# A change to a kernel

A Trainium2 kernel in raw Bass. Each change is traced through the code before it is run; then its result is given, and at the end why.

## The inputs

From the reference program:

~~~python
D_MODEL = 2048
BATCH = 1
SEQ = 256
DEPTH = 1
N_MIXERS = 3
HEAD_DIM = 64
N_HEADS = D_MODEL // HEAD_DIM
BRANCH = N_HEADS * HEAD_DIM
N_KV_A = N_HEADS // 8
KV_A = N_KV_A * HEAD_DIM
WINDOW = 128
BLOCK = 128
NORM_EPS = 1e-6
NEG = -1e30
A_COLS = BRANCH + 2 * KV_A + BRANCH
B_COLS = 4 * BRANCH
C_COLS = 4 * BRANCH + N_HEADS
HEAD_DIM_2 = 128
MOBA_HEADS = 8
MOBA_BLOCK = 256
MOBA_TOPK = 3
DSA_HEADS = 8
IDX_HEADS = 16
IDX_DIM = 64
DSA_TOPK_MAX = 256
D_FF = 4 * D_MODEL
ROPE_THETA = 10000.0
Q_CHUNK = 32
RMS_EPS = 1e-6
MOBA_W = MOBA_HEADS * HEAD_DIM_2
DSA_W = DSA_HEADS * HEAD_DIM_2
IN_SIZES = (3 * MOBA_W, 3 * DSA_W, IDX_HEADS * IDX_DIM, IDX_DIM, IDX_HEADS, D_MODEL, D_MODEL)
D_IN = 3 * MOBA_W + 3 * DSA_W + IDX_HEADS * IDX_DIM + IDX_DIM + IDX_HEADS + 2 * D_MODEL
_drawn_inputs = setup_inputs
def setup_inputs(seed=0):
    out = dict(first_inputs(seed))
    for name, value in second_inputs(seed + 1).items():
        if name != "x":
            out[name + "_2"] = value
    return out
def setup_inputs(seed=0):
    import zlib
    import numpy as np
    out = dict(_drawn_inputs(seed))
    spreads = {}
    factors = {'g_post': 2.715,
     'g_pre_mix_2': 2.948,
     'g_post_mix_2': 65.128,
     'g_pre_ffn_2': 69.134,
     'g_post_ffn_2': 120.921}
    for name, (base, spread) in spreads.items():
        noise = np.random.default_rng([zlib.crc32(name.encode()), seed]).standard_normal(out[name].shape)
        drawn = base * np.exp(spread * noise) if base else spread * noise
        out[name] = __import__('jax').numpy.asarray(drawn.astype(out[name].dtype))
    for name, factor in factors.items():
        out[name] = (out[name] * factor).astype(out[name].dtype)
    return out
~~~

## The kernel

This version passes the check below. Parts that the changes do not touch are left out, as marked.

~~~python
from contextlib import ExitStack
import numpy as np
import concourse.bass as bass
from concourse import mybir
F32 = mybir.dt.float32
F32R = mybir.dt.float32r
ALU = mybir.AluOpType
ACT = mybir.ActivationFunctionType
AX = mybir.AxisListType
P = 128
D = 2048
SEQ = 256
T = SEQ // P
KT = D // P
CH = 512
KG = 2
# ... lines 17 to 21 left out
UPT = KT // KG
AHEAD = 3
# ... lines 24 to 27 left out
DH_A = 64
# ... lines 29 to 32 left out
MASK_W = P + SEQ
# ... lines 34 to 40 left out
COL_QI = 6 * W2
COL_KI = COL_QI + IDX_HEADS * IDX_DIM
KI_COLS = IDX_DIM + IDX_HEADS
COL_GA = COL_KI + KI_COLS
COL_GB = COL_GA + D
SCALE_A = DH_A ** -0.5
# ... lines 47 to 54 left out
TURN_QI, TURN_KI, TURN_QI_2, TURN_GRP, TURN_GATE, TURN_YAB, TURN_YAB_LAST = 13, 14, 15, 16, 28, 30, 39
TURN_WO, TURN_FF1, TURN_FF2, TURNS = 40, 44, 60, 76
# ... lines 57 to 105 left out
def two_block_kernel(nc, x_in, x_t_in, w_in_a, w_out_a, w_ada, w_in_2, w_moba, w_dsa, w_o, w_ff1, w_ff2,
                     b_ada, g_post, g_post_mix, g_post_ffn, sinks, vecs_in, consts_in, out):
    ctx = ExitStack()
    with ctx:
        def sb(name, shape, dt=F32, on=ctx):
            return on.enter_context(nc.sbuf_tensor(name, shape, dt))
        def sem(name):
            return ctx.enter_context(nc.semaphore(name))
# ... lines 114 to 127 left out
        pre_gain = sb("pre_gain", [P, KT])
        pre_shift = sb("pre_shift", [P, KT])
# ... lines 130 to 134 left out
        x_rstd = sb("x_rstd", [P, T])
# ... lines 136 to 161 left out
        with ExitStack() as a:
            sb("pad_o_gated_t", [P, KT, SEQ], on=a)
            y1 = sb("y1", [P, T, D], on=a)
            sq1 = sb("sq1", [P, CH], on=a)
        with ExitStack() as a:
# ... lines 167 to 184 left out
            with ExitStack() as a2:
                y_t = sb("y_t", [P, KT, SEQ], on=a2)
# ... lines 187 to 189 left out
        with ExitStack() as a:
            y2 = sb("y2", [P, T, D], on=a)
# ... lines 192 to 206 left out
        norm_tmp = post_gain[:, 0:2 * KG * SEQ].rearrange("p (b n) -> p b n", b=2)
# ... lines 208 to 212 left out
        banks = [ctx.enter_context(nc.psum_tensor(f"bank{n}", [P, CH], F32)) for n in range(8)]
        PAIR_A, PAIR_B = 0, 1
        pair = [banks[0:2], banks[2:4]]
        SCORES, TURNED, OUTS = 4, 6, 7
        def index_bank(h):
            return pair[PAIR_A][h % 2] if h // 2 % 2 == 0 else banks[SCORES + h % 2]
# ... lines 219 to 247 left out
        mod_ready = sem("mod_ready")
        gain_ready = sem("gain_ready")
        y_squared = sem("y_squared")
        y_last = sem("y_last")
        y_scaled = sem("y_scaled")
        y_stat = sem("y_stat")
        y_root = sem("y_root")
        x_new = sem("x_new")
# ... lines 256 to 265 stand in the diff
        h_lo_ready = sem("h_lo_ready")
        kv_tok = sem("kv_tok")
        k1_turned = sem("k1_turned")
        k1_ready = sem("k1_ready")
        q1_turned = sem("q1_turned")
        q1_t_ready = sem("q1_t_ready")
        kv_cur_ready = sem("kv_cur_ready")
        heads_cur = sem("heads_cur")
# ... lines 274 to 281 left out
        def out_half(step):
            return banks[OUTS][:, step % 2 * SEQ:step % 2 * SEQ + SEQ]
# ... lines 284 to 339 left out
        ADA_OUT = (range(4, 8), range(0, 8), range(0, 8))
        ADA_FF1 = (1, 3, 6)
        ADA_HEADS, ADA_HEADS_LAST, ADA_YAB = (0, 1, 3, 5, 6), (0, 1, 5, 6), (2, 4, 5, 7)
        ADA_TOP = (3, 7)
        ADA_YAB_LAST = (0, 2, 4, 5, 7)
        ADA_WO = ((0, 1, 4, 5, 7), (0, 2, 3, 5, 6), (0, 2, 3, 5, 6))
        ADA_OUT_UNITS = [(n, s) for n, slots in enumerate(ADA_OUT) for s in slots]
# ... lines 347 to 355 stand in the diff
        rest_bank = pair[PAIR_B][0]
        def gate_quarter(q):
            return acc_a[:, q * CH:(q + 1) * CH]
        X_STATS = (0, 3, 9)
        LAST_BANKS = [(t, half * KG + c) for t in range(T) for half in range(2) for c in range(KG)]
        w_a = w_in_a.rearrange("(k p) n -> p k n", p=P)
        w_oa = w_out_a.rearrange("(k p) n -> p k n", p=P)
# ... lines 363 to 397 left out
        def _(sp):
# ... lines 399 to 417 left out
            for s in range(FIRST_BY_K):
                for kk in range(KG):
                    k = KG * s + kk
                    if s == 0:
                        load_xt(k, k, 1)
                    elif kk == 0:
                        load_xt(s + 1, k, KG)
                    sp.dma_start(raw[:, s, kk * CH:(kk + 1) * CH], w_in_a[k * P:(k + 1) * P, D:D + CH])\
                        .then_inc(raw_loaded[s] if kk else first_loaded[s], 16)
            for s in range(FIRST_BY_K, UPT):
                load_xt(s + 1, KG * s, KG)
                load(TURN_KV, s, w_a[:, KG * s:KG * s + KG, D:D + CH], s < SLOTS)
# ... lines 430 to 445 left out
            for s in range(2 * UPT):
                k = KG * (s // 2)
                col, cols = (COL_QI + CH, CH) if s % 2 else (COL_KI, KI_COLS)
# ... lines 449 to 527 left out
        def _(pool):
            def clear_acc(acc):
                pool.memset(acc[:, :], 0.0).then_inc(acc_zero, 1)
            def start_acc(acc, part, n):
                pool.wait_ge(acc_zero, n + 1)
                pool.dma_start(acc[0:1, :], b_ada[:, part * D:(part + 1) * D]).then_inc(acc_init[n], 16)
# ... lines 534 to 581 left out
            pool.wait_ge(h_lo_ready, H_NORM0 + UPT)
# ... lines 583 to 587 left out
            pool.wait_ge(mod_ready, 2)
# ... lines 589 to 642 left out
            pool.wait_ge(mod_ready, 4)
            init_acc(acc_a, GT2, 5)
            pool.wait_ge(h_lo_ready, H_NORM2 + UPT)
# ... lines 646 to 649 left out
        def _(act):
            def split(turn, s, first=False):
                turn, s = turn + s // UPT, s % UPT
                act.wait_ge(raw_loaded[s % SLOTS], (turn * (UPT // SLOTS) + s // SLOTS + 1) * 16)
                if not first:
                    act.wait_ge(mm_done, unit_of(turn, s) - SLOTS + 1)
                act.activation(used(w_hi, turn, s), used(raw, turn, s), ACT.Copy).then_inc(hi_ready, 1)
# ... lines 657 to 661 left out
            def first_squares(t, c):
                act.wait_ge(x_loaded[c], 16)
                act.activation(y1[:, t, c * CH:(c + 1) * CH], x[:, t, c * CH:(c + 1) * CH], ACT.Square,
                               accum_out=x_sq_part[:, t, c:c + 1]).then_inc(x_squared, 1)
            def norm_root():
                act.wait_ge(x_stat, 2)
                act.activation(x_rstd[:, :], x_sq[:, :], ACT.Sqrt).then_inc(x_root, 1)
            def front_root(r):
                act.wait_ge(x_stat, X_STATS[r] + 2)
                act.activation(x_rstd[:, 0:1], x_sq[:, 0:1], ACT.Sqrt).then_inc(x_root, 1)
            def back_root(r):
                act.wait_ge(x_stat, X_STATS[r] + 5)
# ... lines 674 to 705 stand in the diff
            def first_norm(s):
                act.wait_ge(xt_loaded[s + 1], 16)
                for k in range(KG * s, KG * s + KG):
                    first_hi_of(k)
            def first_turn(turn):
                for s in range(FIRST_BY_K):
                    for kk in range(KG):
                        k = KG * s + kk
                        w = slice(kk * CH, (kk + 1) * CH)
                        act.wait_ge(xt_loaded[k if s == 0 else s + 1], 16)
                        first_hi_of(k)
                        if k == 0:
                            act.activation(cond[:, :], vecs[:, V_C:V_C + KT], ACT.Sigmoid).then_inc(cond_sig, 1)
                        act.wait_ge(raw_loaded[s] if kk else first_loaded[s], 16)
                        act.activation(w_hi[:, s, w], raw[:, s, w], ACT.Copy).then_inc(hi_ready if kk else first_hi, 1)
                for s in range(UPT):
# ... lines 722 to 724 left out
                    for t, c in SQUARES_AT.get(s, ()):
# ... lines 726 to 730 left out
            def round_sum(n, part, units):
                act.wait_ge(ada_done, units)
                if n >= 2:
                    act.wait_ge(sum_rows, n - 1)
                act.activation(sum_hi[:, n % 2, :], part, ACT.Copy).then_inc(sum_hi_ready, 1)
            def round_gate(n, q):
                round_sum(SUMS_GATE[n] + q, gate_quarter(q), GATE_UNITS[n])
            def y_roots(r, t, squares):
                act.wait_ge(y_stat, 2 * ((r - 1) * T + t) + 2)
                act.wait_ge(y_squared, squares)
                act.activation(y_rstd[:, t:t + 1], y_sq[:, t, CHUNKS - 1:CHUNKS], ACT.Sqrt, bias=y_var[:, t:t + 1],
                               scale=1.0 / D).then_inc(y_root, 1)
# ... lines 743 to 755 left out
            def round_h(src, s):
                act.activation(h_hi[:, KG * s:KG * s + KG, :], src[:, KG * s:KG * s + KG, :], ACT.Copy)\
                    .then_inc(h_hi_ready, 1)
            def round_y(s):
                act.activation(y_tokens_of(h_hi, s), y_blocks_of(s), ACT.Copy).then_inc(h_hi_ready, 1)
# ... lines 761 to 777 left out
            def keep_keys(t):
                if t == 0:
                    act.wait_ge(x_stat, 3)
                chunk_result(t, TURN_KV, 0)
                kv = pair[PAIR_A][t]
                act.activation(q1_tok[:, t, :].rearrange("p (h r d) -> p h r d", h=KV_A, r=2),
                               kv[:, 0:KV_COLS].rearrange("p (h d) -> p h d", h=KV_A).unsqueeze(2)
                               .to_broadcast([P, KV_A, 2, DH_A]), ACT.Copy, scale=x_rstd[:, t:t + 1]).then_inc(kv_tok, 1)
# ... lines 786 to 793 left out
            def turn_q1(i):
# ... lines 795 to 800 left out
                act.activation(k1_cur[:, :], k1_t[:, bass.ds(i, 1), :], ACT.Copy).then_inc(kv_cur_ready, 1)
                act.activation(v1_cur[:, :, :], v1[:, :, bass.ds(i * DH_A, DH_A)], ACT.Copy).then_inc(kv_cur_ready, 1)
            def bias(i, j):
# ... lines 804 to 806 left out
                act.activation(bias1[:, j % 2, :], dist8, ACT.Copy, scale=slope_cur[:, j:j + 1]).then_inc(bias_ready, 1)
            def attn1_exp(i, k):
# ... lines 809 to 811 left out
                act.activation(s1[:, k % 2, P:MASK_W], s1[:, k % 2, P:MASK_W], ACT.Exp, bias=neg_cur[:, k, 1:2],
                               scale=SCALE_A, accum_out=l_cur[:, k, 1:2]).then_inc(p1_ready, 1)
            def attn1_front(i, m):
                if 1 <= m <= PAIRS_A:
                    act.wait_ge(p1_turned, i * PAIRS_A + m + 1)
                    act.activation(p1_t_flat[:, 0:CH], banks[TURNED][:, :], ACT.Copy)
                    act.activation(p1_t_flat[:, CH:2 * MASK_W], out_half(m + 1), ACT.Copy).then_inc(p1_t_ready, 1)
                if m < PAIRS_A:
                    attn1_exp(i, 2 * m)
                if m >= 2:
                    act.wait_ge(o1_ready, i * PAIRS_A + m - 1)
                    act.activation(o_t[:, m - 2, :], out_half(m), ACT.Copy).then_inc(o1_kept, 1)
# ... lines 824 to 852 left out
            for s in range(UPT):
# ... lines 854 to 859 left out
                if s == 3:
                    act.wait_ge(ident_loaded, 16)
                    act.activation(ones_r[:, :], ones, ACT.Copy).then_inc(ones_ready, 1)
# ... lines 863 to 928 left out
            def attn2_exp(g, half):
                act.wait_ge(neg2_ready, g * 2 + half + 1)
                for k in (2 * half, 2 * half + 1):
                    act.activation(s2[:, k, 0:P], s2[:, k, 0:P], ACT.Exp, bias=m2[:, k, 0:1], scale=SCALE_2,
                                   accum_out=l2[:, k, 0:1])
                    act.activation(s2[:, k, P:MASK_W], s2[:, k, P:MASK_W], ACT.Exp, bias=m2[:, k, 1:2],
                                   scale=SCALE_2, accum_out=l2[:, k, 1:2]).then_inc(p2_ready, 1)
# ... lines 936 to 940 left out
            def group_rest(g, heads=None):
# ... lines 942 to 947 left out
                for t in range(T):
                    chunk_result(t, g * 3 + TURN_GRP + 2, g * 3 + TURN_GRP + 2)
                    act.activation(v2[:, t, :], pair[PAIR_B][t][:, :], ACT.Copy).then_inc(evicted[PAIR_B][t], 1)
# ... lines 951 to 1034 left out
            def round_f(c, b):
                act.wait_ge(f_loaded, c * (16 * QUADS) + 16 * QUADS)
                act.activation(tokens_of(h_hi, b), blocks_of(c), ACT.Copy).then_inc(f_hi_ready, 1)
# ... lines 1038 to 1044 left out
            relu(PAIR_B, 15, TURN_FF1 + 15)
# ... lines 1046 to 1057 left out
            for n, (t, c) in enumerate(LAST_BANKS):
                act.wait_ge(y_last, n + 1)
                act.wait_ge(y_squared, 4 * CHUNKS + n + 1)
                act.activation(f_tok[:, 0, :], banks[t * CHUNKS + c][:, :], ACT.Square, accum_out=y_sq[:, t, c:c + 1])\
                    .then_inc(y_squared, 1)
                if c == CHUNKS - 1:
                    act.wait_ge(y_squared, 4 * CHUNKS + n + 2)
                    act.wait_ge(y_stat, 4 * T + 2 * t + 2)
                    act.activation(y_rstd[:, t:t + 1], y_sq[:, t, c:c + 1], ACT.Sqrt, bias=y_var[:, t:t + 1],
                                   scale=1.0 / D).then_inc(y_root, 1)
        @block.vector
        def _(dve):
            def split(turn, s):
                turn, s = turn + s // UPT, s % UPT
                dve.wait_ge(hi_ready, unit_of(turn, s) + 1)
                dve.tensor_tensor(used(w_lo, turn, s), used(raw, turn, s), used(w_hi, turn, s).bitcast(F32),
                                  ALU.subtract).then_inc(lo_ready, 1)
            def add_ada(m, slot, acc, k, half, loads):
# ... lines 1076 to 1078 left out
                part = acc[:, half * (D // 2):(half + 1) * (D // 2)]
                dve.scalar_tensor_tensor(part, ada_slot(slot), cond[:, bass.ds(k, 1)], part, ALU.mult, ALU.add)\
# ... lines 1081 to 1085 left out
            def y_stats(r, t, squares):
                n = 2 * ((r - 1) * T + t)
                dve.wait_ge(y_squared, squares)
                dve.tensor_reduce(y_var[:, t:t + 1], y_sq[:, t, 0:CHUNKS - 1], AX.X, ALU.add).then_inc(y_stat, 1)
                dve.wait_ge(y_stat, n + 1)
                dve.tensor_scalar(y_var[:, t:t + 1], y_var[:, t:t + 1], 1.0 / D, EPS, ALU.mult, ALU.add)\
                    .then_inc(y_stat, 1)
            def add_residual(r, t, y):
# ... lines 1094 to 1097 left out
                for c in range(CHUNKS):
                    piece = x[:, t, c * CH:(c + 1) * CH]
                    dve.scalar_tensor_tensor(piece, y[:, t, c * CH:(c + 1) * CH], y_rstd[:, t:t + 1], piece,
                                             ALU.mult, ALU.add).then_inc(x_new, 1)
            def residual_turn(r, turn, p, uses, y):
# ... lines 1103 to 1105 left out
                    y_stats(r, t, (r * CHUNKS - 1) * T + 1)
                for t in range(T):
                    if t:
                        front_stats(r)
                    scale_y(p, t, (r * CHUNKS - 1) * T + t + 2, CHUNKS - 1, y)
                    for q in (PAIR_A, PAIR_B):
                        dve.wait_ge(evicted[q][t], uses[q])
                    add_residual(r, t, y)
# ... lines 1114 to 1120 stand in the diff
                dve.wait_ge(x_stat, 1)
                dve.tensor_scalar(x_sq[:, :], x_sq[:, :], 1.0 / D, EPS, ALU.mult, ALU.add).then_inc(x_stat, 1)
                dve.wait_ge(x_root, 1)
                dve.reciprocal(x_rstd[:, :], x_rstd[:, :]).then_inc(x_stat, 1)
            def mean_of(t, chunks, n):
                dve.tensor_reduce(x_sq[:, t:t + 1], x_sq_part[:, t, 0:chunks], AX.X, ALU.add).then_inc(x_stat, 1)
                dve.wait_ge(x_stat, n)
                dve.tensor_scalar(x_sq[:, t:t + 1], x_sq[:, t:t + 1], 1.0 / D, EPS, ALU.mult, ALU.add)\
                    .then_inc(x_stat, 1)
# ... lines 1130 to 1138 stand in the diff
            def back_stats(r, y):
                dve.wait_ge(x_root, 2 * r)
# ... lines 1141 to 1151 stand in the diff
                    dve.wait_ge(h_lo_ready, 2 * UPT * r + s - 1)
                for kk in range(KG):
# ... lines 1154 to 1160 stand in the diff
                    dve.tensor_tensor(h_lo[:, k, :], norm_tmp[:, 0, k * SEQ:(k + 1) * SEQ], h_hi[:, k, :].bitcast(F32),
                                      ALU.subtract).then_inc(h_lo_ready if k else h_front_ready, 1)
            def norm_lo(r, s):
                dve.wait_ge(n_rounded, KT * r + KG * (s + 1))
                both = slice(KG * s, KG * (s + 1))
                dve.tensor_tensor(h_lo[:, both, :], two(norm_tmp[:, s % 2, :]), h_hi[:, both, :].bitcast(F32), ALU.subtract)\
                    .then_inc(h_lo_ready, 1)
            def first_lo_of(k):
                dve.wait_ge(n_rounded, k + 1)
                return dve.scalar_tensor_tensor(h_lo[:, k, :], x_t[:, k, :], vecs[:, V_PRE + k:V_PRE + k + 1],
                                                h_hi[:, k, :].bitcast(F32), ALU.mult, ALU.subtract)
            def first_turn(turn):
                for s in range(FIRST_BY_K):
                    for kk in range(KG):
                        w = slice(kk * CH, (kk + 1) * CH)
                        first_lo_of(KG * s + kk).then_inc(h_lo_ready if kk else first_h, 1)
                        if s == 0 and kk == 0:
                            dve.wait_ge(cond_sig, 1)
                            dve.tensor_tensor(cond[:, :], cond[:, :], vecs[:, V_C:V_C + KT], ALU.mult)\
                                .then_inc(cond_ready, 1)
                        dve.wait_ge(hi_ready if kk else first_hi, s + 1)
                        dve.tensor_tensor(w_lo[:, s, w], raw[:, s, w], w_hi[:, s, w].bitcast(F32), ALU.subtract)\
                            .then_inc(lo_ready if kk else first_lo, 1)
                for s in range(FIRST_BY_K, UPT + AHEAD):
                    if s < UPT:
                        first_lo_of(KG * s)
                        first_lo_of(KG * s + 1).then_inc(h_lo_ready, 1)
                    split(turn, s)
# ... lines 1189 to 1208 stand in the diff
                                  h_hi[:, KG * s:KG * s + KG, :].bitcast(F32), ALU.subtract).then_inc(h_lo_ready, 1)
            def low_y(s):
                dve.wait_ge(h_hi_ready, UPT + s + 1)
                dve.tensor_tensor(y_tokens_of(h_lo, s), y_blocks_of(s), y_tokens_of(h_hi.bitcast(F32), s), ALU.subtract)\
                    .then_inc(h_lo_ready, 1)
            def read_mod(r):
                dve.wait_ge(mod_columns, 2 * r - 1)
                gain = (V_MIX, V_FFN)[r - 1]
                dve.tensor_copy(pre_shift[:, 0:MOD_READ], mod_bank(r)[:, KT:KT + MOD_READ])
                dve.scalar_tensor_tensor(pre_gain[:, :], mod_bank(r)[:, 0:KT], 1.0, vecs[:, gain:gain + KT], ALU.add,
                                         ALU.mult).then_inc(mod_ready, 1)
                dve.wait_ge(mod_ready, 2 * r - 1)
            def read_rest(r):
                dve.wait_ge(mod_columns, 2 * r)
                dve.tensor_copy(pre_shift[:, MOD_READ:KT], rest_bank[:, KT + MOD_READ:2 * KT]).then_inc(mod_ready, 1)
                dve.wait_ge(mod_ready, 2 * r)
# ... lines 1225 to 1230 left out
            def gate_gain(n, q, bank):
                dve.wait_ge(gain_loaded[n + 1], 16)
                dve.wait_ge(sum_rows, SUMS_GATE[n] + q + 1)
                part = post_gain[:, q * CH:(q + 1) * CH]
                dve.tensor_tensor(part, banks[bank][:, :], part, ALU.mult).then_inc(gain_ready, 1)
# ... lines 1236 to 1240 left out
            def scale_y(p, t, n, col, y):
                dve.wait_ge(y_squared, n)
                dve.tensor_tensor(y[:, t, col * CH:(col + 1) * CH], pair[p][t][:, :],
                                  post_gain[:, col * CH:(col + 1) * CH], ALU.mult).then_inc(evicted[p][t], 1)
# ... lines 1245 to 1255 left out
            dve.tensor_scalar(sink_sc[:, :], sink[:, :], 1.0 / SCALE_A, None, ALU.mult).then_inc(sink_scaled, 1)
# ... lines 1257 to 1260 left out
            def attn1_scores(i, j):
# ... lines 1262 to 1268 left out
                for t, (c0, c1) in enumerate(((0, P), (P, MASK_W))):
                    ins = dve.tensor_tensor_reduce(s1[:, j % 2, c0:c1], banks[SCORES + j % 2][:, c0:c1],
                                                   bias1[:, j % 2, c0:c1], 1.0, LOWEST, ALU.add, ALU.max,
                                                   m1[:, j % 2, t:t + 1])
                ins.then_inc(s1_masked, 1)
                dve.wait_ge(s1_masked, h + 3)
                dve.tensor_scalar(neg_cur[:, j, :], m1[:, j % 2, :], sink_cur[:, j:j + 1], -SCALE_A, ALU.max, ALU.mult)\
                    .then_inc(neg1_ready, 1)
            def sums1(i):
                dve.wait_ge(p1_ready, i * GROUP_A + GROUP_A)
                dve.tensor_tensor(sink_e[:, :, :], neg_cur[:, :, :],
                                  sink_raw_cur[:, :].unsqueeze(2).to_broadcast([P, GROUP_A, T]), ALU.add)\
                    .then_inc(l1_step, 1)
            def gate_z(i):
                for t in range(T):
                    dve.wait_ge(z_sig, i * T + t + 1)
                    dve.scalar_tensor_tensor(z_silu[:, t, :], pair[PAIR_A][t][:, :], x_rstd[:, t:t + 1], z_silu[:, t, :],
                                             ALU.mult, ALU.mult).then_inc(evicted[PAIR_A][t], 1)
            def gate_o(i):
                dve.wait_ge(sink_exp, i + 1)
                dve.tensor_tensor(l_cur[:, :, :], l_cur[:, :, :], sink_e[:, :, :], ALU.add).then_inc(l1_step, 1)
# ... lines 1290 to 1293 left out
                for t in range(T):
                    dve.wait_ge(evicted[PAIR_A][t], i + 2)
                    part = z_silu[:, t, :].rearrange("p (j d) -> p j d", d=DH_A)
                    inv = l_cur[:, :, t:t + 1].to_broadcast([P, GROUP_A, DH_A])
                    dve.tensor_tensor(part, part, inv, ALU.mult).then_inc(o_gated, 1)
            def gate_turned(i):
                dve.wait_ge(o1_kept, (i + 1) * PAIRS_A + 1)
                for t in range(T):
                    tokens = slice(t * P, (t + 1) * P)
                    dve.wait_ge(og_turned, i * T + T + t + 1)
                    dve.tensor_tensor(o_gated_t[:, bass.ds(i * 4, 4), tokens], two(banks[TURNED + t][:, :], 4),
                                      o_t[:, :, tokens], ALU.mult).then_inc(og_ready, 1)
# ... lines 1306 to 1327 left out
            def attn1_turns(i, rows_at, gain_at):
                for n in range(2 * UPT):
# ... lines 1330 to 1334 left out
                    if n in rows_at:
                        at = rows_at.index(n)
                        ada_first(i * 12 + 4, at, acc_b, i * 2 + at // 2)
                    if n in gain_at:
                        at = gain_at.index(n)
# ... lines 1340 to 1350 left out
            for n in range(CHUNKS - 1):
                for s in range(UPT):
# ... lines 1353 to 1361 left out
                    if s in ADA_OUT[n]:
                        n_ada = ADA_OUT_UNITS.index((n, s))
# ... lines 1364 to 1369 left out
                for t in range(T):
                    scale_y((n + 1) % 2, t, n * T + t + 2, n, y1)
            residual_turn(1, TURN_QI - 1, PAIR_A, (7, 6), y1)
            def rope(src, rows, parts, stepped, use, t, n, heads, half, cos0, sin0):
                cols = heads * 2 * half
# ... lines 1375 to 1377 left out
                ra = rope_a[:, 0:cols].rearrange("p (h r d) -> p h r d", h=heads, r=2)
                rb = rope_b[:, 0:cols].rearrange("p (h r d) -> p h r d", h=heads, r=2)
# ... lines 1380 to 1383 left out
                dve.tensor_tensor(ra, xin, cos_2, ALU.mult)
                dve.scalar_tensor_tensor(rb[:, :, 0, :], xin[:, :, 1, :], -1.0, sin_h, ALU.mult, ALU.mult)
                dve.tensor_tensor(rb[:, :, 1, :], xin[:, :, 0, :], sin_h, ALU.mult).then_inc(stepped, 1)
                dve.wait_ge(stepped, use + 1)
                a, b = (r[:, 0:cols].rearrange("p (h j d) -> p h j d", h=heads, j=parts) for r in (rope_a, rope_b))
                for dst in rows:
                    ins = dve.tensor_tensor(dst, a, b, ALU.add)
                ins.then_inc(rot_ready, 1)
            def index_add(h):
# ... lines 1393 to 1395 left out
                for t, (c0, c1) in enumerate(((0, P), (P, MASK_W))):
                    base = (score if h else causal)[:, c0:c1]
                    ins = dve.scalar_tensor_tensor(score[:, c0:c1], s2[:, h % 2, c0:c1], w_idx[:, t, h:h + 1], base,
                                                   ALU.mult, ALU.add)
                ins.then_inc(i_added, 1)
            def top_round(r):
                if r:
                    dve.wait_ge(top_step, 2 * r)
                for t, (c0, c1) in enumerate(((0, P), (P, MASK_W))):
                    ins = dve.max(top8[:, t, :], score[:, c0:c1])
                ins.then_inc(top_step, 1)
                dve.wait_ge(top_step, 2 * r + 1)
# ... lines 1408 to 1414 stand in the diff
                rows = rot[:, t, :].rearrange("p (h r d) -> p h r d", h=CH // IDX_DIM, r=2)
                rope(pair[PAIR_A][t][:, :], (rows,), 2, evicted[PAIR_A][t], 7 + n // 2, t, n, CH // IDX_DIM,
                     IDX_DIM // 2, C_COSI, C_SINI)
            for t in range(T):
                rope_index(TURN_QI, t)
            for s in range(2 * UPT):
                split(TURN_KI, s + AHEAD)
            for t in range(T):
                dve.wait_ge(ki_turned, t + 1)
                ki = banks[SCORES + t]
                dve.tensor_scalar(w_idx[:, t, :], ki[:, IDX_DIM:KI_COLS], IDX_SCALE, None, ALU.mult)\
# ... lines 1426 to 1443 left out
            def attn2_scores(g, half):
                for k in (2 * half, 2 * half + 1):
# ... lines 1446 to 1449 left out
                    for t, (c0, c1) in enumerate(((0, P), (P, MASK_W))):
                        ins = dve.tensor_tensor_reduce(s2[:, k, c0:c1], banks[SCORES + k][:, c0:c1],
                                                       mask_cur[:, c0:c1], 1.0, LOWEST, ALU.add, ALU.max, m2[:, k, t:t + 1])
                    ins.then_inc(s2_masked, 1)
                dve.wait_ge(s2_masked, g * 4 + 2 * half + 2)
                both = m2[:, 2 * half:2 * half + 2, :]
                dve.tensor_scalar(both, both, -SCALE_2, None, ALU.mult).then_inc(neg2_ready, 1)
            p_by_quad = p_blk.rearrange("p (j h b d) -> p h b j d", j=QUADS, h=4, b=3)
            def attn2_norm(g):
# ... lines 1459 to 1461 left out
                for k in range(4):
                    dve.tensor_scalar(p_by_quad[:, k, 0], s2[:, k, 0:P].rearrange("p (j d) -> p j d", j=QUADS),
                                      l2_inv[:, k, 0:1], None, ALU.mult)
                    ins = dve.tensor_scalar(p_by_quad[:, k, 1:3],
                                            s2[:, k, P:MASK_W].rearrange("p (b j d) -> p b j d", b=2, j=QUADS),
                                            l2_inv[:, k, 1:2], None, ALU.mult)
                ins.then_inc(p2_normed, 1)
# ... lines 1469 to 1473 left out
            def attn2_low(g):
                for b in range(2):
                    dve.wait_ge(o2_hi, g * 2 + b + 1)
                    heads = bass.ds(g * 4 + 2 * b, 2)
                    dve.tensor_tensor(o_lo[:, heads, :], two(banks[TURNED + b][:, :]), o_hi[:, heads, :].bitcast(F32),
# ... lines 1479 to 1535 left out
            dve.tensor_scalar(score[:, :], score[:, :], PICKED_BELOW, MASKED, ALU.is_gt, ALU.mult).then_inc(mask_ready, 1)
            dve.wait_ge(mask_ready, 2)
            dve.tensor_tensor(masks[:, 1, :], score[:, :], causal, ALU.add).then_inc(mask_ready, 1)
# ... lines 1539 to 1544 left out
            for s in range(UPT):
# ... lines 1546 to 1550 left out
                if s >= 4:
                    gate_gain(0, s - 4, SCORES + s % 2)
                if s % 2:
                    ada(96, 4 + s // 2, acc_b, 2 + s // 4)
            def gate_ya(c):
                for t in range(T):
# ... lines 1557 to 1560 left out
                    dve.tensor_tensor(y_tok[:, t, :], pair[PAIR_A][t][:, :], gate_a[:, t, :], ALU.mult)\
                        .then_inc(evicted[PAIR_A][t], 1)
            def gate_y(c):
                for t in range(T):
                    chunk_result(t, c * 3 + TURN_YAB, c * 4 + CHUNK_YAB + 1)
                    dve.wait_ge(evicted[PAIR_B][t], c * 2 + 16)
                    dve.tensor_tensor(gate_b[:, t, :], pair[PAIR_B][t][:, :], gate_b[:, t, :], ALU.mult)\
                        .then_inc(evicted[PAIR_B][t], 1)
                for t in range(T):
                    dve.wait_ge(evicted[PAIR_A][t], c * 2 + 15)
                    dve.wait_ge(evicted[PAIR_B][t], c * 2 + 17)
                    dve.tensor_tensor(y_tok[:, t, :], y_tok[:, t, :], gate_b[:, t, :], ALU.add).then_inc(y_tok_ready, 1)
# ... lines 1573 to 1577 left out
            with dve.Fori(0, CHUNKS - 1) as c:
                for s in range(UPT):
# ... lines 1580 to 1582 left out
                    if s in ADA_YAB:
                        n_ada = ADA_YAB.index(s)
# ... lines 1585 to 1589 left out
                for part in range(2):
                    for s in range(UPT):
                        split(c * 3 + TURN_YAB + 1 + part, s + AHEAD)
                        if s % 2:
                            ada(c * 12 + 108 + part * 4, s // 2, acc_b, c * 4 + 4 + part * 2 + s // 4)
            for s in range(UPT):
# ... lines 1596 to 1598 left out
                if s in ADA_YAB_LAST:
                    n_ada = ADA_YAB_LAST.index(s)
# ... lines 1601 to 1605 left out
            for n in range(CHUNKS - 1):
                for s in range(UPT):
# ... lines 1608 to 1611 left out
                    if s in ADA_WO[n]:
                        n_ada = len(ADA_YAB_LAST) + ADA_WO_UNITS.index((n, s))
                        ada(140, n_ada, acc_a, 6 + n_ada // 2)
                for t in range(T):
                    scale_y(n % 2, t, (CHUNKS + n) * T + t + 2, n, y2)
            residual_turn(2, TURN_FF1 - 1, PAIR_B, (23, 25), y2)
            by_quadrant = f_blk.rearrange("p (j b t r) -> p t b j r", j=QUADS, b=CH // P, t=T)
            def square(p, use, c):
                if not (isinstance(c, int) and c == 0):
                    dve.wait_ge(f_written, c * 16)
                for t in range(T):
                    dve.wait_ge(evicted[p][t], use + 1)
# ... lines 1624 to 1630 stand in the diff
                for s in range(UPT):
                    split(c + 1 + TURN_FF1, s + AHEAD)
                    if s in ADA_FF1[0:units]:
                        n = n0 + ADA_FF1.index(s)
                        ada(m, n, acc_a, k0 + n // 2)
            with dve.Fori(0, 5) as it:
                for b in range(2):
                    ff1_turn(it * 2 + b, 3, it * 6 + 160, 3 * b, it * 3)
# ... lines 1639 to 1646 left out
            for s in range(UPT):
                split(TURN_FF2 - 1, s + AHEAD)
                if s % 2 == 0:
                    if s:
                        gate_gain(1, s // 2 - 1, SCORES + (s // 2 - 1) % 2)
# ... lines 1652 to 1654 left out
            gate_gain(1, 3, SCORES + 1)
# ... lines 1656 to 1667 left out
            def last_stats(t, squares):
                n = 2 * (2 * T + t)
                dve.wait_ge(y_squared, squares)
                dve.tensor_reduce(y_var[:, t:t + 1], y_sq[:, t, 0:CHUNKS - 1], AX.X, ALU.add).then_inc(y_stat, 1)
                dve.wait_ge(y_stat, n + 1)
                dve.tensor_scalar(y_var[:, t:t + 1], y_var[:, t:t + 1], 1.0 / D, EPS, ALU.mult, ALU.add)\
                    .then_inc(y_stat, 1)
            dve.wait_ge(gain_ready, 8)
            for n, (t, c) in enumerate(LAST_BANKS):
# ... lines 1677 to 1679 left out
                dve.tensor_tensor(y2[:, t, c * CH:(c + 1) * CH], banks[t * CHUNKS + c][:, :],
                                  post_gain[:, c * CH:(c + 1) * CH], ALU.mult).then_inc(y_scaled, 1)
                if c == CHUNKS - 1:
                    dve.wait_ge(y_scaled, n + 1)
                    add_residual(3, t, y2)
        @block.tensor
        def _(pe):
# ... lines 1687 to 1690 left out
            def unit_tile(s, t, hi, lo, k0, p, first, last, cols=CH):
                for kk in range(KG):
                    w = slice(kk * CH, kk * CH + cols)
                    mm = three(pair[p][t][:, 0:cols], hi[:, k0 + kk, t * P:(t + 1) * P],
                               lo[:, k0 + kk, t * P:(t + 1) * P], w_hi[:, s % SLOTS, w], w_lo[:, s % SLOTS, w],
                               first and kk == 0, last and kk == KG - 1)
                return mm
            def unit(turn, s, hi, lo, k0, p, use, first, last, cols=CH):
                pe.wait_ge(lo_ready, unit_of(turn, s) + 1)
                for t in range(T):
                    if first and not (isinstance(use, int) and use == 0):
                        pe.wait_ge(evicted[p][t], use)
                    mm = unit_tile(s, t, hi, lo, k0, p, first, last, cols)
# ... lines 1704 to 1706 left out
            def chunk_unit(turn, s, p, use, h=None, cols=CH):
                if h is not None:
                    pe.wait_ge(h_lo_ready, h + s + 1)
                unit(turn, s, h_hi, h_lo, KG * s, p, use, s == 0, s == UPT - 1, cols)
            def mod_sums(bank, columns):
                for c in columns:
                    acc, k = (acc_a, acc_b)[c // KT], c % KT
                    ins = pe.matmul(bank[:, c:c + P], acc[:, k * P:(k + 1) * P], ones, start=True, stop=True)
                return ins
            def residual_turn(r, turn, p, use):
# ... lines 1717 to 1722 left out
                for t in range(T):
                    for s in range(TILE_FROM, UPT):
# ... lines 1725 to 1729 left out
                        elif t:
                            mm.then_inc(mm_done, 1)
            def turn_rows(src, t, n, dst, ready):
                for b in range(n):
                    ins = pe.transpose(dst[:, b * P:(b + 1) * P], src[:, t, b * P:(b + 1) * P], ident)
                ins.then_inc(ready, 1)
            def turn_x(y, s, t):
                for kk in range(KG):
                    k = KG * s + kk
# ... lines 1739 to 1753 stand in the diff
            def front_unit(r, turn, p, use, h):
                pe.wait_ge(lo_ready, unit_of(turn, 0) + 1)
                for t in range(T):
                    pe.wait_ge(evicted[p][t], use)
                for kk in range(KG):
                    if kk:
                        pe.wait_ge(h_lo_ready, h + 1)
                    else:
                        pe.wait_ge(h_front_ready, r)
                    w = slice(kk * CH, (kk + 1) * CH)
                    for t in range(T):
                        mm = three(pair[p][t][:, :], h_hi[:, kk, t * P:(t + 1) * P], h_lo[:, kk, t * P:(t + 1) * P],
                                   w_hi[:, 0, w], w_lo[:, 0, w], kk == 0, False)
                mm.then_inc(mm_done, 1)
            def norm_turn(r, turn, p, use, h, y):
# ... lines 1769 to 1776 stand in the diff
                    if s:
# ... lines 1778 to 1784 stand in the diff
                    pe.matmul(banks[OUTS][:, 0:P], s1[:, 0, 0:P], s1[:, 0, 0:P], start=True, stop=True)
            def first_turn(turn, p):
                for s in range(FIRST_BY_K):
                    for kk in range(KG):
                        pe.wait_ge(h_lo_ready if kk else first_h, s + 1)
                        pe.wait_ge(lo_ready if kk else first_lo, s + 1)
                        w = slice(kk * CH, (kk + 1) * CH)
                        k = KG * s + kk
# ... lines 1793 to 1798 left out
            def rows(n, bank):
# ... lines 1800 to 1802 left out
                pe.matmul(banks[bank][:, :], ones_r[:, :], sum_hi[:, n % 2, :], start=True, stop=False)
                pe.wait_ge(sum_lo_ready, n + 1)
                pe.matmul(banks[bank][:, :], ones_r[:, :], sum_lo[:, :], start=False, stop=True)\
# ... lines 1806 to 1812 left out
            for s in range(UPT):
                chunk_unit(TURN_Q, s, PAIR_B, 0)
                if s == 5:
                    pe.wait_ge(ident_loaded, 16)
                    for t in range(T):
                        pe.wait_ge(kv_tok, t + 1)
                        turn_rows(q1_tok, t, KV_A, banks[TURNED + t], k1_turned)
            def turn_q1(i):
                pe.wait_ge(og_ready, i * T + T)
                for t in range(T):
                    pe.wait_ge(evicted[PAIR_B][t], i + 1)
                    turn_rows(q1_tok, t, 4, banks[TURNED + t], q1_turned)
            def scores1_pair(i, k):
# ... lines 1826 to 1829 left out
                lanes = (slice(0, DH_A), slice(DH_A, 2 * DH_A))
                for n, lane in enumerate(lanes):
                    pe.matmul(banks[SCORES + n][:, 0:P], q1_t[lane, k // 2, 0:P], k1_cur[lane, 0:P],
                              start=True, stop=True)
                for n, lane in enumerate(lanes):
                    pe.matmul(banks[SCORES + n][:, P:MASK_W], q1_t[lane, k // 2, P:SEQ], k1_cur[lane, :],
                              start=True, stop=True).then_inc(s1_ready, 1)
            def outs1_pair(i, m):
# ... lines 1838 to 1841 left out
                lanes = (slice(0, DH_A), slice(DH_A, 2 * DH_A))
                for n, lane in enumerate(lanes):
                    pe.matmul(out[lane, :], v1_cur[:, 0, :], p1_t[:, n, 0:SEQ], start=True, stop=False)
                for n, lane in enumerate(lanes):
                    ins = pe.matmul(out[lane, P:SEQ], v1_cur[:, 1, :], p1_t[:, n, SEQ:MASK_W], start=False, stop=True)
                ins.then_inc(o1_ready, 1)
            def turn_pair(i, m):
# ... lines 1849 to 1851 left out
                for b in range(6):
                    dst = banks[TURNED][:, b * P:(b + 1) * P] if b < 4 else out_half(m + 1)[:, (b - 4) * P:(b - 3) * P]
                    ins = pe.transpose(dst, s1[:, b // 3, b % 3 * P:(b % 3 + 1) * P], ident)
                ins.then_inc(p1_turned, 1)
# ... lines 1856 to 2116 left out
~~~

## The check

Each version is built for the chip and then run in the instruction-level simulator with its race detector on. The run must end, and the outputs must be finite and agree with the reference within bounds. A version can fail by a data race, a semaphore race, a deadlock, NaN or inf, wrong values, a read of memory that it has not written, or a refusal by the build. The simulator fills memory that was never written with NaN and refuses most reads of bytes that still belong to an earlier tile.

## Change 1, to the kernel above

~~~diff
--- before.py
+++ after.py
@@ -256,10 +256,11 @@
         x_squared = sem("x_squared")
         x_stat = sem("x_stat")
         x_root = sem("x_root")
-        xs_front = sem("xs_front")
-        xs_ready = sem("xs_ready")
+        xs_vector = sem("xs_vector")
+        xs_scalar = sem("xs_scalar")
         n_turned = sem("n_turned")
-        n_scaled = sem("n_scaled")
+        n_vector = sem("n_vector")
+        n_scalar = sem("n_scalar")
         n_rounded = sem("n_rounded")
         h_front_ready = sem("h_front_ready")
         h_hi_ready = sem("h_hi_ready")
@@ -347,9 +348,16 @@
         ADA_WO_UNITS = [(n, s) for n, slots in enumerate(ADA_WO) for s in slots]
         TILE_FROM = UPT - SLOTS
         MOD_IN_TURN = 3
-        FRONT = KG * P
         MOD_FIRST, MOD_REST = range(3, 22), (range(22, 28), range(28, 2 * KT))
-        XS_PIECES = ((FRONT, CH), (CH, 2 * CH), (2 * CH, 3 * CH), (3 * CH, D))
+        X_PARTS = (slice(0, SEQ), slice(SEQ, CH), slice(CH, 2 * CH), slice(2 * CH, 3 * CH), slice(3 * CH, D))
+        X_BY_VECTOR = ((0, 0), (0, 1), (1, 0), (0, 3), (0, 4))
+        X_BY_SCALAR = ((1, 1), (0, 2), (1, 2), (1, 3), (1, 4))
+        UNITS_VECTOR, UNITS_SCALAR = (0, 2, 4, 6, 7), (1, 3, 5)
+        TURN_X_BEHIND = {0: (2, 3), 2: (4, 5), 4: (6, 7)}
+        def parts_done(parts, r, t, n):
+            return len(parts) * (r - 1) + parts.index((t, n)) + 1
+        def units_done(units, r, s):
+            return KG * (len(units) * (r - 1) + units.index(s) + 1)
         MOD_READ = 6
         def mod_bank(r):
             return pair[PAIR_B if r == 1 else PAIR_A][1]
@@ -674,32 +682,56 @@
                 act.wait_ge(x_squared, T * CHUNKS * (r + 1))
                 act.activation(x_rstd[:, 1:2], x_sq_part[:, 1, CHUNKS - 1:CHUNKS], ACT.Sqrt, bias=x_sq[:, 1:2],
                                scale=1.0 / D).then_inc(x_root, 1)
-            def scale_x(r, y, n):
-                if n == 0:
-                    act.wait_ge(x_stat, X_STATS[r] + 6)
-                cols = slice(*XS_PIECES[n])
-                for t in range(T):
-                    act.activation(y[:, t, cols], x[:, t, cols], ACT.Copy, scale=x_rstd[:, t:t + 1]).then_inc(xs_ready, 1)
+            def scale_x(y, t, n):
+                act.activation(y[:, t, X_PARTS[n]], x[:, t, X_PARTS[n]], ACT.Copy, scale=x_rstd[:, t:t + 1])\
+                    .then_inc(xs_scalar, 1)
             def norm_front(r):
                 for k in range(KG):
-                    act.wait_ge(n_scaled, KT * (r - 1) + k + 1)
+                    act.wait_ge(n_vector, units_done(UNITS_VECTOR, r, 0) - KG + k + 1)
                     act.activation(h_hi[:, k, :], norm_tmp[:, 0, k * SEQ:(k + 1) * SEQ], ACT.Copy).then_inc(n_rounded, 1)
+            def norm_shift(r, s):
+                act.wait_ge(n_turned, UPT * (r - 1) + s + 1)
+                act.wait_ge(mod_ready, 2 * r - (KG * s < MOD_READ))
+                if s >= 2:
+                    act.wait_ge(h_lo_ready, 2 * UPT * r + s - 1)
+                for kk in range(KG):
+                    k = KG * s + kk
+                    cols = slice(kk * SEQ, (kk + 1) * SEQ)
+                    act.activation(norm_tmp[:, s % 2, cols], banks[SCORES + s % 4][:, cols], ACT.Identity,
+                                   bias=pre_shift[:, k:k + 1], scale=pre_gain[:, k:k + 1]).then_inc(n_scalar, 1)
             def norm_hi(r, s):
-                act.wait_ge(n_scaled, KT * (r - 1) + KG * (s + 1))
+                if s in UNITS_VECTOR:
+                    act.wait_ge(n_vector, units_done(UNITS_VECTOR, r, s))
+                else:
+                    act.wait_ge(n_scalar, units_done(UNITS_SCALAR, r, s))
                 act.activation(h_hi[:, KG * s:KG * (s + 1), :], two(norm_tmp[:, s % 2, :]), ACT.Copy)\
                     .then_inc(n_rounded, KG)
             def norm_turn(r, turn, y):
-                scale_x(r, y, 0)
+                act.wait_ge(x_stat, X_STATS[r] + 6)
+                scale_x(y, 1, 1)
+                scale_x(y, 0, 2)
                 norm_front(r)
-                scale_x(r, y, 1)
+                norm_shift(r, 1)
                 norm_hi(r, 1)
+                scale_x(y, 1, 2)
                 split(turn, 2)
-                for s in range(UPT):
-                    split(turn, s + AHEAD)
-                    if s in (0, 2):
-                        scale_x(r, y, 2 + s // 2)
-                    if s + 2 < UPT:
-                        norm_hi(r, s + 2)
+                norm_shift(r, 3)
+                norm_hi(r, 2)
+                split(turn, 3)
+                norm_hi(r, 3)
+                scale_x(y, 1, 3)
+                for s in (4, 5):
+                    split(turn, s)
+                norm_hi(r, 4)
+                norm_shift(r, 5)
+                norm_hi(r, 5)
+                scale_x(y, 1, 4)
+                for s in (6, 7):
+                    split(turn, s)
+                for s in (6, 7):
+                    norm_hi(r, s)
+                for s in range(UPT, UPT + AHEAD):
+                    split(turn, s)
             def first_hi_of(k):
                 act.activation(h_hi[:, k, :], x_t[:, k, :], ACT.Copy, scale=vecs[:, V_PRE + k:V_PRE + k + 1])\
                     .then_inc(n_rounded, 1)
@@ -1114,7 +1146,7 @@
                     if t == 0:
                         split(turn, UPT)
                 back_stats(r, y)
-                norm_first(r, turn)
+                norm_first(r, turn + 1)
             def norm_stats():
                 dve.wait_ge(x_squared, T * CHUNKS)
                 dve.tensor_reduce(x_sq[:, :], x_sq_part[:, :, :], AX.X, ALU.add).then_inc(x_stat, 1)
@@ -1130,9 +1162,9 @@
             def invert_root(t, n):
                 dve.reciprocal(x_rstd[:, t:t + 1], x_rstd[:, t:t + 1]).then_inc(x_stat, 1)
                 dve.wait_ge(x_stat, n)
-            def scale_front(t, y):
-                dve.tensor_scalar(y[:, t, 0:FRONT], x[:, t, 0:FRONT], x_rstd[:, t:t + 1], None, ALU.mult)\
-                    .then_inc(xs_front, 1)
+            def scale_x(y, t, n):
+                dve.tensor_scalar(y[:, t, X_PARTS[n]], x[:, t, X_PARTS[n]], x_rstd[:, t:t + 1], None, ALU.mult)\
+                    .then_inc(xs_vector, 1)
             def front_stats(r):
                 dve.wait_ge(x_squared, T * CHUNKS * r + CHUNKS)
                 mean_of(0, CHUNKS, X_STATS[r] + 1)
@@ -1141,11 +1173,12 @@
                 invert_root(0, X_STATS[r] + 3)
                 dve.wait_ge(x_squared, T * CHUNKS * (r + 1) - 1)
                 mean_of(1, CHUNKS - 1, X_STATS[r] + 4)
-                scale_front(0, y)
+                scale_x(y, 0, 0)
                 read_mod(r)
+                scale_x(y, 0, 1)
                 dve.wait_ge(x_root, 2 * r + 1)
                 invert_root(1, X_STATS[r] + 6)
-                scale_front(1, y)
+                scale_x(y, 1, 0)
             def norm_scale(r, s):
                 dve.wait_ge(n_turned, UPT * (r - 1) + s + 1)
                 if s >= 2:
@@ -1154,7 +1187,7 @@
                     k = KG * s + kk
                     cols = slice(kk * SEQ, (kk + 1) * SEQ)
                     dve.tensor_scalar(norm_tmp[:, s % 2, cols], banks[SCORES + s % 4][:, cols], pre_gain[:, k:k + 1],
-                                      pre_shift[:, k:k + 1], ALU.mult, ALU.add).then_inc(n_scaled, 1)
+                                      pre_shift[:, k:k + 1], ALU.mult, ALU.add).then_inc(n_vector, 1)
             def norm_front(r):
                 for k in range(KG):
                     dve.wait_ge(n_rounded, KT * r + k + 1)
@@ -1189,20 +1222,28 @@
             def norm_first(r, turn):
                 norm_scale(r, 0)
                 norm_front(r)
-                norm_scale(r, 1)
-                split(turn, UPT + 1)
+                split(turn, 1)
                 norm_lo(r, 1)
                 norm_scale(r, 2)
-                split(turn, UPT + 2)
-            def norm_turn(r, turn):
-                for s in range(UPT):
-                    split(turn, s + AHEAD)
-                    if s == 0:
-                        read_rest(r)
-                    if s + 3 < UPT:
-                        norm_scale(r, s + 3)
-                    if s + 2 < UPT:
-                        norm_lo(r, s + 2)
+                read_rest(r)
+                split(turn, 2)
+                norm_lo(r, 2)
+            def norm_turn(r, turn, y):
+                split(turn, 3)
+                norm_lo(r, 3)
+                scale_x(y, 0, 3)
+                norm_scale(r, 4)
+                split(turn, 4)
+                norm_lo(r, 4)
+                split(turn, 5)
+                norm_lo(r, 5)
+                scale_x(y, 0, 4)
+                for s in (6, 7):
+                    norm_scale(r, s)
+                    split(turn, s)
+                    norm_lo(r, s)
+                for s in range(UPT, UPT + AHEAD):
+                    split(turn, s)
             def low_h(src, s, done):
                 dve.wait_ge(h_hi_ready, done + s + 1)
                 dve.tensor_tensor(h_lo[:, KG * s:KG * s + KG, :], src[:, KG * s:KG * s + KG, :],
@@ -1408,7 +1449,7 @@
                 for t, (c0, c1) in enumerate(((0, P), (P, MASK_W))):
                     ins = dve.match_replace(score[:, c0:c1], top8[:, t, :], score[:, c0:c1], PICKED)
                 ins.then_inc(top_step, 1)
-            norm_turn(1, TURN_QI)
+            norm_turn(1, TURN_QI, y1)
             def rope_index(turn, t):
                 n = 0 if turn == TURN_QI else 2
                 chunk_result(t, turn, turn)
@@ -1624,7 +1665,7 @@
                     dve.tensor_tensor(f_tok[:, t, :], f_tok[:, t, :], f_tok[:, t, :], ALU.mult).then_inc(f_sq, 1)
                     dve.wait_ge(f_sq, c * T + t + 1)
                     dve.transpose(by_quadrant[:, t], f_tok[:, t, :]).then_inc(f_blocked, 1)
-            norm_turn(2, TURN_FF1)
+            norm_turn(2, TURN_FF1, y2)
             square(PAIR_A, 23, 0)
             dve.wait_ge(acc_init[5], 16)
             def ff1_turn(c, units=0, m=0, n0=0, k0=0):
@@ -1739,15 +1780,20 @@
                     ins = pe.transpose(banks[SCORES + s % 4][:, kk * SEQ + t * P:kk * SEQ + (t + 1) * P],
                                        y[:, t, k * P:(k + 1) * P], ident)
                 return ins
-            def turn_x_front(r, y, t):
-                pe.wait_ge(xs_front, T * (r - 1) + t + 1)
-                ins = turn_x(y, 0, t)
-                if t:
-                    ins.then_inc(n_turned, 1)
+            def turn_x_front(r, y):
+                for t in range(T):
+                    pe.wait_ge(xs_vector, parts_done(X_BY_VECTOR, r, t, 0))
+                    ins = turn_x(y, 0, t)
+                ins.then_inc(n_turned, 1)
             def turn_x_unit(r, y, s):
-                pe.wait_ge(xs_ready, (r - 1) * len(XS_PIECES) * T + (s // 2 + 1) * T)
-                if s >= 4:
-                    pe.wait_ge(n_scaled, KT * (r - 1) + KG * (s - 3))
+                part = s // 2 + 1
+                if (0, part) in X_BY_VECTOR:
+                    pe.wait_ge(xs_vector, parts_done(X_BY_VECTOR, r, 0, part))
+                pe.wait_ge(xs_scalar, parts_done(X_BY_SCALAR, r, 1, part))
+                if s - 4 in UNITS_VECTOR:
+                    pe.wait_ge(n_vector, units_done(UNITS_VECTOR, r, s - 4))
+                elif s >= 4:
+                    pe.wait_ge(n_scalar, units_done(UNITS_SCALAR, r, s - 4))
                 for t in range(T):
                     ins = turn_x(y, s, t)
                 ins.then_inc(n_turned, 1)
@@ -1769,8 +1815,7 @@
                 mod_sums(mod_bank(r), MOD_FIRST).then_inc(mod_columns, 1)
                 pe.wait_ge(evicted[PAIR_B][0], (6, 25)[r - 1])
                 mod_sums(rest_bank, MOD_REST[0])
-                for t in range(T):
-                    turn_x_front(r, y, t)
+                turn_x_front(r, y)
                 turn_x_unit(r, y, 1)
                 mod_sums(rest_bank, MOD_REST[1]).then_inc(mod_columns, 1)
                 for s in range(UPT):
@@ -1778,7 +1823,7 @@
                         chunk_unit(turn, s, p, use, h)
                     else:
                         front_unit(r, turn, p, use, h)
-                    for turned in ((2, 3), (4, 5), (), (6, 7), (), (), (), ())[s]:
+                    for turned in TURN_X_BEHIND.get(s, ()):
                         turn_x_unit(r, y, turned)
             def idle_products(n):
                 for _ in range(n):
~~~

### Trace

1. The hunks in order.
 - Semaphores: `xs_front`, `xs_ready`, `n_scaled` become `xs_vector`, `xs_scalar`, `n_vector`, `n_scalar`.
 - Constants: `X_PARTS`, the ownership tuples, `TURN_X_BEHIND`, `parts_done`, `units_done`; `FRONT` and `XS_PIECES` go.
 - ScalarE: per-part `scale_x`, a new `norm_shift` (PSUM banks 5 and 7 into `norm_tmp`), a two-way wait in `norm_hi`, and a hand-ordered `norm_turn`.
 - VectorE: `norm_first(r, turn + 1)`, `scale_x`, one more part in `back_stats`, `n_vector` in `norm_scale`, reordered `norm_first` and `norm_turn(r, turn, y)`, and two call sites with `y1` and `y2`.
 - TensorE: `turn_x_front`, `turn_x_unit` with new waits, and transposes of units 2 to 7 placed behind product units 0, 2, 4.

2. Do the part counts match issue order? VectorE issues (0,0), (0,1), (1,0) in `back_stats`, then `scale_x(y, 0, 3)` and `scale_x(y, 0, 4)`. That is `X_BY_VECTOR`. ScalarE issues (1,1), (0,2), (1,2), (1,3), (1,4), which is `X_BY_SCALAR`. Each gives 5 increments per r, and `parts_done` uses `len(parts) * (r - 1)`. The Trainium skill's tensor engine page calls the ScalarE and VectorE queues strict FIFO, and each semaphore has one incrementing engine, so the thresholds name one increment each.

3. Do the parts cover what the transposes read? Unit 0 reads columns 0:256, waiting for `xs_vector` 1 and 3. Unit 1 reads 256:512, part 1: `xs_vector` 2, `xs_scalar` 1. Units 2 and 3 read 512:1024, part 2: (0,2) is ScalarE's and precedes (1,2), so `xs_scalar` 3 covers both. Units 4 and 5 need `xs_vector` 4, `xs_scalar` 4; units 6 and 7 need 5 and 5. All ten pieces are written before their read.

4. Inputs of the scaling: VectorE scales t=0 after `invert_root(0, X_STATS[r] + 3)`, and t=1 part 0 after `invert_root(1, X_STATS[r] + 6)`. ScalarE waits for `X_STATS[r] + 6`, hence both columns of `x_rstd`. Could the added (0,1) on VectorE overwrite y or read x too early? `front_stats` has waited for all four squares of t=0. The residual adds that read y precede on VectorE, and the squares follow `x_new`. For t=1, `back_root` waits for `x_squared` at T*CHUNKS*(r+1) before its root. Closed.

5. Unit counts: VectorE runs `norm_scale` for 0, 2, then 4, 6, 7, two increments each, so `n_vector` goes 2, 4, 6, 8, 10 at r=1. ScalarE runs `norm_shift` 1, 3, 5, so `n_scalar` goes 2, 4, 6. `norm_front` waits for 1 and 2; at r=2, `units_done` is 12, so it waits for 11 and 12 above a base of 10. `n_rounded` still rises in unit order 0 to 7, as `norm_lo` expects.

6. The modulation vectors now reach ScalarE. `norm_shift(r, 1)` reads columns 2 and 3; 2 < `MOD_READ`, so it waits for 2r-1, after the copy of shift columns 0:6 and the full gain. Unit 3 reads 6 and 7; 6 < 6 is false, so it waits for 2r, after `read_rest`. Unit 5 also waits for 2r. On VectorE, unit 2 uses columns 4 and 5 before `read_rest`; unit 4 comes after it. No unwritten column is read.
 The next `read_mod` cannot overwrite these early: `norm_lo(1, 5)` waits on rounding that follows `norm_shift(1, 5)`.

7. `norm_tmp` slot reuse across engines: slot 1 goes unit 1, 3, 5 (ScalarE), then 7 (VectorE). `norm_shift(r, 3)` waits for `h_lo_ready` 16r+2, the count after `norm_lo(1)`; unit 5 waits for 16r+4; `norm_scale(7)` for 16r+6. Each `norm_lo` waits for the rounding of its unit, so both readers are done. Slot 0 works alike for 2, 4, 6. The first ScalarE write into slot 1, `post_gain` columns 512:1024, could meet an old VectorE `scale_y` read; it follows `x_stat` +6, which VectorE issues after those reads. Same-engine read after write is guarded too: `norm_hi` waits on `n_scalar`.

8. PSUM: units use banks 4+s%4. Unit 4 waits for `n_vector` of unit 0, unit 5 for `n_scalar` 2 of unit 1, unit 6 for `n_vector` 4, unit 7 for `n_scalar` 4. The skill's PSUM page makes any two engines on one bank and quadrant a collision. ScalarE reads bank 5 or 7 while VectorE reads 4 or 6, and TensorE re-enters each only after its reader. `n_turned` is incremented by the last transpose of a unit. Later users of banks 5 and 7 follow `h_lo_ready`, which transitively contains ScalarE's read.

9. Does the split sequence survive? VectorE formerly did `split(turn, UPT + 1)` and `UPT + 2` on the earlier turn; the shifted turn makes them `split(turn, 1)` and 2. `norm_turn` then does 3, 4, 5, 6, 7, 8, 9, 10. ScalarE does 2, 3, then 4, 5, 6, 7, 8, 9, 10. None is dropped or repeated. The `SLOTS` value is left out; UPT=8 and `UPT // SLOTS` with AHEAD=3 fit 4.

10. Deadlock walk, first part. TensorE turns 0 and 1 and finishes the rest sums before product 0. ScalarE rounds unit 0, shifts and rounds unit 1, scales (1,2), splits 2. VectorE does `norm_lo(1)` and needs turn 2 for `norm_scale(2)`. Product 0 needs only `norm_front` and split 0, so turns 2 and 3 follow. ScalarE's shift 3 needs `mod_ready` 2r: `read_rest` precedes VectorE's `split(turn, 2)` and `norm_lo(r, 2)`, and does not need shift 3. No cycle there.

11. Middle: ScalarE does `norm_hi` 2, split 3, `norm_hi` 3, scale (1,3). VectorE does split 3, `norm_lo` 3, scale (0,3), then waits for turn 4. TensorE turns 4 after product 2, which needs only `norm_lo` 2 and split 2. ScalarE's splits 4 and 5 need products 0 and 1, both issued before turn 4. VectorE's unit 4 is scaled before its split 4, so `norm_hi` 4 is met. Shift 5 needs turn 5 and `norm_lo` 3: met.

12. Last part: turns 6 and 7 sit behind product 4, which needs `norm_lo` 4 and split 4. They need parts (0,4) and (1,4), both before VectorE's `norm_scale(6)` and ScalarE's split 6. Splits 6 and 7 need products 2 and 3. Then `norm_scale` 6, split 6, rounding 6, `norm_lo` 6, `norm_scale` 7, rounding 7 proceed in alternation. Splits 8 to 10 need products 4 to 6, whose inputs `norm_lo` 4, 5, 6 stand earlier. The walk ends without a cycle.

13. Legality and values: `ACT.Identity` reads PSUM fp32, writes SBUF fp32, with `[P, 1]` scale and bias; the skill's ScalarE page gives func(scale*in+bias), one fused rounding, and an identity budget of 1 ULP. That matches multiply then add closely. High and low parts both derive from the same `norm_tmp`, so the pair stays consistent.

14. Weighing: every new threshold was matched with one increment, and no circular wait was found. The riskiest new access is ScalarE's `norm_shift` on `norm_tmp` slot 1 and bank 5 or 7; `act.wait_ge(h_lo_ready, 2 * UPT * r + s - 1)` and the `n_scalar` wait in `turn_x_unit` close it. Left-out lines, such as a remaining user of a removed name, are the residual risk. The forecast is a pass.

Verdict before the run: it passes the check (chance of passing: 88 in 100).

### Result

The version passed the check. It also gave the right result on a Trainium2 chip.

## Why change 1 passed

A near version deadlocked:

~~~text
DeadlockException: Deadlock detected!
simulate(): machine quiescent with 8 timeline(s) still parked — deadlock:
  Core 0: DVE waits for ACT, ACT waits for DVE.
  The program has branches, so an instruction said to be still to come may never run.
  Core 0: DVE is stuck at I-5072 (TensorTensor, kernel.py:1199): n_rounded (Sem174) is 20 and must be >= 22. ACT I-2701 (Activation, kernel.py:707) would add 2, but comes 4 instructions after I-2697, where ACT is stuck; 14 more instructions would add to it.
[cut]
~~~

From that version to this one:

~~~diff
--- before.py
+++ after.py
@@ -1226,8 +1226,8 @@
                 norm_lo(r, 1)
                 norm_scale(r, 2)
+                read_rest(r)
                 split(turn, 2)
                 norm_lo(r, 2)
             def norm_turn(r, turn, y):
-                read_rest(r)
                 split(turn, 3)
                 norm_lo(r, 3)
~~~

The easiest place to break was the position of `read_rest(r)` on VectorE. ScalarE's new `norm_shift(r, 3)` needs shift columns 6 and 7. Since `KG * s < MOD_READ` is 6 < 6, false, it waits for `mod_ready` 2r, the increment that ends `read_rest`. `norm_hi(r, 2)` stands behind that shift on ScalarE, and VectorE's `norm_lo(r, 2)` waits for the rounding it gives.

In the near version `read_rest(r)` opened `norm_turn`, after `norm_lo(r, 2)`. At r=1 that call waits for `KT * r + KG * (s + 1)` = 16 + 6 = 22. The message shows VectorE at I-5072 with `n_rounded` at 20, so units 0 and 1 were rounded. ScalarE I-2701 would add 2, but stands 4 instructions after I-2697, where ScalarE is stuck. By the hunk headers, line 707 is the activation in `norm_hi`, so with unit 2 the next to be rounded I-2701 is `norm_hi(1, 2)`. The printed part of the message does not name the semaphore at I-2697, but in the code ahead of `norm_hi(1, 2)` the wait left unmet is that of `norm_shift(1, 3)` for `mod_ready` 2.

Here `read_rest(r)` follows `norm_scale(r, 2)` and precedes `norm_lo(r, 2)`. It waits for `mod_columns` 2r, which TensorE raises before product 0, so it needs nothing from shift 3. The deciding rule comes from the code: a producer must not stand behind a wait that its consumer's engine satisfies only later. The Trainium skill states the strict FIFO queues of both engines.

The trace in hindsight. The forecast was right. Step 10 decided it: "`read_rest` precedes VectorE's `split(turn, 2)` and `norm_lo(r, 2)`, and does not need shift 3"; step 6 supplied the 2r threshold.

Step 10 is false in "Product 0 needs only `norm_front` and split 0": `front_unit` also waits for `evicted[p][t]`. Step 8 is incomplete in "VectorE reads 4 or 6": unit 7 puts VectorE on bank 7 too, after `n_scalar` 4 at r=1 covered ScalarE's read of unit 3.

Step 14 ranked the `norm_tmp` and bank access above the `read_rest` position that the near run shows to be fatal. Step 9 rested on `SLOTS`, whose line is left out. The pass settles the doubt about a remaining user of a removed name in the built code.

To carry over. When work moves to a second engine, list each value it now waits for, and check that the producer's call stands before any wait on results queued behind that work.
